# A change to a kernel

A Trainium2 kernel in Tile for eight cores. Each change is traced through the code before it is run; then its result is given, and at the end why.

## The inputs

From the reference program:

~~~python
D_MODEL = 2048
BATCH = 1
SEQ = 256
DEPTH = 1
MLA_HEADS = 8
Q_LORA = 512
KV_LORA = 512
QK_NOPE = 128
QK_ROPE = 64
V_DIM = 128
ROPE_THETA = 10000.0
Q_BLOCK = 128
DIL_HEADS = 8
DIL_DIM = 128
DIL_PATTERNS = ((128, 1), (512, 4), (2048, 16))
DIL_BLOCK = 64
N_BRANCH = 2
D_FF = -(-8 * D_MODEL // (3 * 256)) * 256
RMS_EPS = 1e-6
NEG_INF = -1e30
D_IN = Q_LORA + KV_LORA + QK_ROPE + 3 * DIL_HEADS * DIL_DIM + N_BRANCH * D_MODEL
kernel_name = "hybrid_mla_dilated_gated_encoder"
_drawn_inputs = setup_float32
def setup_float32(seed: int = 0) -> dict:
    key = jax.random.key(0)
    ks = jax.random.split(key, 22)
    def dense(k, fan_in, fan_out):
        return jax.random.normal(k, (DEPTH, fan_in, fan_out), jnp.float32) * fan_in ** -0.5
    def gain(k, n):
        return 1.0 + 0.05 * jax.random.normal(k, (DEPTH, n), jnp.float32)
    return {
        "x": jax.random.normal(ks[0], (BATCH, SEQ, D_MODEL), jnp.float32),
        "g_mix": gain(ks[1], D_MODEL),
        "w_in": dense(ks[2], D_MODEL, D_IN),
        "b_gate": 0.02 * jax.random.normal(ks[3], (DEPTH, N_BRANCH * D_MODEL), jnp.float32),
        "g_cq": gain(ks[4], Q_LORA),
        "w_uq": dense(ks[5], Q_LORA, MLA_HEADS * (QK_NOPE + QK_ROPE)),
        "g_ckv": gain(ks[6], KV_LORA),
        "w_ukv": dense(ks[7], KV_LORA, MLA_HEADS * (QK_NOPE + V_DIM)),
        "g_q_nope": gain(ks[8], QK_NOPE),
        "g_q_rope": gain(ks[9], QK_ROPE),
        "g_k_nope": gain(ks[10], QK_NOPE),
        "g_k_rope": gain(ks[11], QK_ROPE),
        "g_q_dil": gain(ks[12], DIL_DIM),
        "g_k_dil": gain(ks[13], DIL_DIM),
        "w_o_mla": dense(ks[14], MLA_HEADS * V_DIM, D_MODEL),
        "w_o_dil": dense(ks[15], DIL_HEADS * DIL_DIM, D_MODEL),
        "w_o": dense(ks[16], D_MODEL, D_MODEL),
        "g_ffn": gain(ks[17], D_MODEL),
        "w_gate_up": dense(ks[18], D_MODEL, 2 * D_FF),
        "w_down": dense(ks[19], D_FF, D_MODEL),
    }
def setup_float32(seed=0):
    import zlib
    import numpy as np
    out = dict(_drawn_inputs(seed))
    spreads = {}
    factors = {'g_mix': 3.71,
     'b_gate': 8.0,
     'g_cq': 8.0,
     'g_ckv': 8.0,
     'g_q_nope': 8.0,
     'g_q_rope': 8.0,
     'g_k_nope': 8.0,
     'g_k_rope': 8.0,
     'g_q_dil': 8.0,
     'g_k_dil': 8.0,
     'g_ffn': 7.393}
    for name, (base, spread) in spreads.items():
        noise = np.random.default_rng([zlib.crc32(name.encode()), seed]).standard_normal(out[name].shape)
        drawn = base * np.exp(spread * noise) if base else spread * noise
        out[name] = __import__('jax').numpy.asarray(drawn.astype(out[name].dtype))
    for name, factor in factors.items():
        out[name] = (out[name] * factor).astype(out[name].dtype)
    return out
def setup_inputs():
    return {k: jnp.asarray(v).astype(jnp.bfloat16) for k, v in setup_float32(0).items()}
~~~

## The kernel

This version passes the check below.

~~~python
import numpy as np
from concourse import mybir
import concourse.bass as bass
from concourse.libnrt import TRN2_NUM_CORES_PER_NODE
from concourse.replica_groups import get_cc_xor_peer_info
F32 = mybir.dt.float32
F16 = mybir.dt.float16
BF = mybir.dt.bfloat16
ACT = mybir.ActivationFunctionType
ALU = mybir.AluOpType
AX = mybir.AxisListType
EPS = 1e-6
CORES = ("core_a", "core_b", "hbm")
def input_shard_spec():
    col = (None, None, CORES)
    return {
        "w_uq": col,
        "w_ukv": col,
        "w_o_mla": col,
        "w_o_dil": col,
        "w_o": col,
        "w_down": col,
        "g_ffn": (None, CORES),
    }
def _consts():
    inv = (np.float32(10000.0) ** (-np.arange(0, 64, 2, dtype=np.float32) / np.float32(64))).astype(np.float32)
    ang = np.arange(256, dtype=np.float32)[:, None] * inv[None, :]
    cos, sin = np.cos(ang).astype(np.float32), np.sin(ang).astype(np.float32)
    rope = np.concatenate([cos, cos, -sin, sin], axis=1).reshape(2, 128, 128).transpose(1, 0, 2).reshape(128, 256).astype(np.float16)
    d = np.abs(np.arange(128)[:, None] - np.arange(384)[None, :] + 128)
    cnt = (d <= 64).astype(np.float64) + (d % 4 == 0) + (d % 16 == 0)
    bias = np.stack([
        np.where(cnt > 0, -(2.0 ** -(h + 1)) * d + np.log(np.maximum(cnt, 1)), -1e30) for h in range(8)
    ]).astype(np.float32)
    return np.eye(128, dtype=np.float16), np.ascontiguousarray(rope), np.ascontiguousarray(bias)
def kernel(tc, ins, outs):
    with tc.manual_schedule(engines={mybir.EngineType.PE, mybir.EngineType.SP, mybir.EngineType.Activation, mybir.EngineType.DVE, mybir.EngineType.Pool}):
        _kernel(tc, ins, outs)
def _kernel(tc, ins, outs):
    nc = tc.nc
    out = outs[0]
    id_np, rope_np, bias_np = _consts()
    id_d = nc.inline_tensor(id_np, name="id_tab")
    rope_d = nc.inline_tensor(rope_np, name="rope_tab")
    bias_d = nc.inline_tensor(bias_np, name="bias_tab")
    PE, V, A, G = nc.tensor, nc.vector, nc.scalar, nc.gpsimd
    with tc.sbuf_pool(name="sb", bufs=1) as sb, tc.psum_pool(name="ps", bufs=1) as pp:
        def ps(bank, shape, dt=F32):
            return pp.tile(shape, dt, name=f"ps{bank}", tag=f"b{bank}")
        SYNC = mybir.DependencyInfo(mybir.DependencyClass.Sync, mybir.DependencyReason.DATA)
        id16 = sb.tile([128, 128], F16, name="id16")
        xt = sb.tile([128, 2, 2048], BF, name="xt", tag="wo")
        xv = ins["x"][0].rearrange("(b p) c -> p b c", p=128)
        nc.sync.dma_start(out=xt[:, 0, :], in_=xv[:, 0, :])
        A.dma_start(out=id16[:], in_=id_d[:, :])
        A.dma_start(out=xt[:, 1, :], in_=xv[:, 1, :])
        vec = sb.tile([16, 128], BF, name="vec")
        vec2 = sb.tile([18, 128], BF, name="vec2")
        rows = lambda n: ins[n][0].rearrange("(a b) -> a b", b=128)
        A.dma_start(out=vec[:], in_=rows("g_mix"))
        pid = nc.sync.partition_id()
        par = V.partition_id() % 2
        own, other = par * 128, (1 - par) * 128
        G.dma_start(out=vec2[0:4, :], in_=rows("g_cq"))
        G.dma_start(out=vec2[4:8, :], in_=rows("g_ckv"))
        for i, n in enumerate(("g_q_dil", "g_k_dil", "g_q_nope", "g_k_nope")):
            G.dma_start(out=vec2[8 + i:9 + i, :], in_=rows(n))
        G.dma_start(out=vec2[12:14, :], in_=rows("g_ffn"))
        grow = sb.tile([1, 128], BF, name="grow")
        G.dma_start(out=grow[:, 0:64], in_=ins["g_q_rope"][0:1, :])
        G.dma_start(out=grow[:, 64:128], in_=ins["g_k_rope"][0:1, :])
        win = ins["w_in"][0].rearrange("(k p) c -> p k c", p=128)
        wc = sb.tile([128, 16, 128], BF, name="wc", tag="wc")
        reg = sb.tile([128, 15360], BF, name="reg")
        wqk = reg[:, 0:4096].rearrange("p (k c) -> p k c", k=8)
        wv = reg[:, 4096:6144].rearrange("p (k c) -> p k c", k=8)
        wg = reg[:, 7168:15360].rearrange("p (k s c) -> p k s c", k=16, s=2)
        wkr = sb.tile([128, 16, 8], BF, name="wkr")
        wuq = sb.tile([128, 4, 192], BF, name="wuq")
        wukv = sb.tile([128, 4, 256], BF, name="wukv")
        bias = sb.tile([128, 384], F32, name="bias")
        rope = sb.tile([128, 2, 128], F16, name="rope")
        wod = sb.tile([128, 8, 256], BF, name="wod")
        woa = sb.tile([128, 8, 256], BF, name="woa", tag="woa")
        xr = sb.tile([128, 2, 256], BF, name="xr")
        wgu0 = sb.tile([128, 16, 2, 320], BF, name="wgu0")
        wgu1 = reg[:, 0:12288].rearrange("p (k s c) -> p k s c", k=16, s=2)
        wdn = sb.tile([128, 8, 5, 256], BF, name="wdn")
        done = []
        W = 4
        def load(out, in_, after=None):
            d = nc.sync.dma_start(out=out, in_=in_)
            if len(done) >= W:
                tc.add_manual_dep(d.ins, done[-W].ins.name, SYNC, reason="queue depth")
            if after is not None:
                tc.add_manual_dep(d.ins, after.ins.name, SYNC, reason="queue order")
            done.append(d)
        def halves(n=2):
            return [slice(h * (16 // n), (h + 1) * (16 // n)) for h in range(n)]
        for ks in halves():
            load(wc[:, ks, :], win[:, ks, bass.ds(pid * 128, 128)])
        bg = ins["b_gate"][0].rearrange("(s c) -> s c", s=2)
        load(vec2[14:18, :], bg[:, bass.ds(pid * 256, 256)].rearrange("s (a b) -> s a b", b=128))
        def load_pair(dst, j, after=None):
            load(dst, win[:, bass.ds(pid % 2 * 8, 8), bass.ds(pid // 2 * 256 + (1088 + 1024 * j), 256)], after)
        def load_g(s, h, after=None):
            load(wg[:, halves()[h], s, :], win[:, halves()[h], bass.ds(pid * 256 + (4160 + 2048 * s), 256)], after)
        load_pair(wqk[:, :, 0:256], 0)
        load(wkr[:], win[:, :, bass.ds(pid * 8 + 1024, 8)])
        load_pair(wqk[:, :, 256:512], 1)
        load(wuq[:], ins["w_uq"][0].rearrange("(k p) c -> p k c", p=128))
        qkm = sb.tile([128, 4, 256], F16, name="qkm")
        epsc = sb.tile([128, 1], F32, name="epsc")
        ones = sb.tile([128, 128], F32, name="ones")
        onesb = sb.tile([128, 128], BF, name="onesb")
        warm = sb.tile([128, 512], BF, name="warm")
        V.memset(warm[:], 0.0)
        V.memset(epsc[:], EPS)
        V.memset(ones[:], 1.0)
        V.memset(onesb[:], 1.0)
        V.memset(qkm[:], 0.0)
        A.preload_act_table_set("natural_log_exp_and_others")
        idbf = sb.tile([128, 128], BF, name="idbf")
        call = sb.tile([128, 8, 128], F32, name="call")
        call16 = call[:].bitcast(F16)
        callb = call[:].bitcast(BF)
        cst = sb.tile([128, 8, 18], F32, name="cst")
        stall = sb.tile([128, 8, 2], F32, name="stall")
        oall = [sb.tile([128, 8, 256], BF, name=f"oall{i}") for i in range(2)]
        zall = [sb.tile([128, 8, 256], BF, name=f"zall{i}") for i in range(2)]
        h2 = sb.tile([128, 2, 8, 256], BF, name="h2")
        a5 = sb.tile([128, 8, 256], BF, name="a5")
        o2 = sb.tile([64, 8, 256], BF, name="o2")
        rqk = sb.tile([128, 2, 2, 128], F16, name="rqk")
        rv = sb.tile([128, 2, 128], F16, name="rv")
        h2all = [h2[:, i] for i in range(2)]
        aall = [oall[0][:], oall[1][:], zall[0][:], zall[1][:], callb, a5[0:64]]
        outall = [h2[:, i] for i in range(2)]
        stages = [call, cst, stall, *oall, *zall, h2, a5, o2, rqk, rv]
        with tc.collective(replica_groups=[list(range(8))], shared_outs=[d[:] for d in stages], sems=20) as cc:
            nsem = [0]
            def gather(dst, src):
                sem = cc.sems[nsem[0]]
                nsem[0] += 1
                inc = cc.remote_dma_broadcast_einops(dst, src, remote_sem=sem, repeat="R p f -> S p R f")
                cc.wait_inc(sem, inc, acquire=[dst])
            def swap(dst, src):
                sem = cc.sems[nsem[0]]
                nsem[0] += 1
                for arm in tc.SwitchCoreId([mybir.EngineType.Pool], n=TRN2_NUM_CORES_PER_NODE):
                    peer = get_cc_xor_peer_info(arm.logical, 1, node_id_4=arm.node_id_4)
                    cc.remote_dma(dst, src, remote_sem=sem, pid=peer.peer_pid, routing_id=peer.peer_routing_id, dma_engine_mask=peer.peer_dma_mask)
                cc.wait_inc(sem, 16, acquire=[dst])
            def keep_warm(bank, n):
                p = ps(bank, [128, 512])
                for _ in range(n):
                    PE.matmul(p[:], warm[:, 0:128], warm[:], start=True, stop=True)
            keep_warm(6, 10)
            hT = sb.tile([128, 16, 256], F16, name="hT")
            sx = sb.tile([128, 2, 2], F32, name="sx")
            rx = sb.tile([128, 2], F32, name="rx")
            dg = sb.tile([128, 2, 128], F16, name="dg")
            jka = sb.tile([128, 1024], BF, name="jka", tag="jka")
            jkv = sb.tile([128, 1152], BF, name="jkv", tag="jkv")
            def squares(tb, n):
                A.activation(jka[:, 0:n], xt[:, tb, 0:n], ACT.Square, accum_out=sx[:, tb, 0:1])
                V.scalar_tensor_tensor(jkv[:, 0:2048 - n], xt[:, tb, n:2048], 1.0, xt[:, tb, n:2048], ALU.mult, ALU.mult, accum_out=sx[:, tb, 1:2])
            def diag(tb):
                V.scalar_tensor_tensor(rx[:, tb:tb + 1], sx[:, tb, 0:1], 2048 * EPS, sx[:, tb, 1:2], ALU.add, ALU.add)
                A.activation(rx[:, tb:tb + 1], rx[:, tb:tb + 1], ACT.Ln, scale=1.0 / 2048)
                A.activation(rx[:, tb:tb + 1], rx[:, tb:tb + 1], ACT.Exp, scale=-0.5)
                A.mul(dg[:, tb, :], id16[:], rx[:, tb:tb + 1])
            def turn(tb, q, on_v):
                ts = slice(tb * 128, (tb + 1) * 128)
                p_x = ps(tb * 4 + q, [128, 4, 128])
                for j in range(4):
                    k = q * 4 + j
                    PE.matmul(p_x[:, j, :], xt[:, tb, k * 128:(k + 1) * 128], dg[:, tb, :], start=True, stop=True)
                if on_v:
                    V.tensor_tensor(hT[:, q * 4:q * 4 + 4, ts], p_x[:], gm[:, q * 4:q * 4 + 4].unsqueeze(2).broadcast_to([128, 4, 128]), ALU.mult)
                else:
                    for j in range(4):
                        k = q * 4 + j
                        A.mul(hT[:, k, ts], p_x[:, j, :], gm[:, k:k + 1])
            squares(0, 1024)
            diag(0)
            V.tensor_copy(idbf[:], id16[:])
            p_v = ps(7, [128, 16], BF)
            PE.transpose(p_v[:], vec[:], idbf[0:16, 0:16])
            gm = sb.tile([128, 16], F32, name="gm")
            squares(1, 960)
            V.tensor_copy(gm[:], p_v[:])
            diag(1)
            turn(0, 0, True)
            turn(0, 1, False)
            turn(0, 2, True)
            turn(0, 3, False)
            keep_warm(6, 4)
            turn(1, 0, True)
            turn(1, 1, False)
            turn(1, 2, True)
            turn(1, 3, True)
            def hsta(k, tb):
                return hT[:, k, tb * 128:(tb + 1) * 128]
            p_c = ps(0, [128, 256])
            arrive = [(0, 0), (0, 2), (0, 1), (1, 0), (1, 2), (0, 3), (1, 3), (1, 1)]
            for i, (tb, q) in enumerate(arrive):
                for k in range(4 * q, 4 * q + 4):
                    PE.matmul(p_c[:, tb * 128:(tb + 1) * 128], wc[:, k, :], hsta(k, tb), start=i == 0 and k == 4 * q, stop=i == 7 and k == 4 * q + 3)
            p_s = ps(1, [128, 18])
            p_v2 = ps(7, [128, 18], BF)
            PE.transpose(p_v2[:], vec2[:], idbf[0:18, 0:18])
            vT = sb.tile([128, 18], F32, name="vT")
            p_gr = ps(6, [128, 128])
            PE.matmul(p_gr[:], onesb[0:1, :], grow[:], start=True, stop=True)
            for tb in range(2):
                for k in range(16):
                    PE.matmul(p_s[:, 2 + 8 * tb:10 + 8 * tb], hsta(k, tb), wkr[:, k, :], start=k == 0, stop=k == 15)
            pay = sb.tile([128, 128], F32, name="pay")
            pay16 = pay[:].bitcast(F16)
            csq = sb.tile([128, 256], BF, name="csq")
            hown = sb.tile([128, 8, 256], F16, name="hown")
            V.tensor_copy(hown[:], hT[:, bass.ds(par * 8, 8), :])
            pay_i = V.tensor_copy(pay16, p_c[:])
            gather(call[:], pay[:])
            A.activation(csq[:], pay16, ACT.Square)
            for tb in range(2):
                PE.matmul(p_s[:, tb:tb + 1], csq[:, tb * 128:(tb + 1) * 128], onesb[:, 0:1], start=True, stop=True)
            pst = sb.tile([128, 18], F32, name="pst")
            pi = V.tensor_copy(pst[:], p_s[:])
            gather(cst[:], pst[:])
            load(wukv[:], ins["w_ukv"][0].rearrange("(k p) c -> p k c", p=128), pay_i)
            V.tensor_copy(vT[:], p_v2[:])
            gr = sb.tile([128, 2, 64], F32, name="gr")
            A.copy(gr[:], p_gr[:].rearrange("p (a b) -> p a b", a=2))
            hb = sb.tile([128, 4], F32, name="hb")
            V.tensor_scalar(hb[:], vT[:, 14:18], 0.5, None, ALU.mult)
            gg = sb.tile([128, 2], F32, name="gg")
            V.tensor_tensor(gg[:], vT[:, 8:12:2], vT[:, 9:12:2], ALU.mult)
            wuq16 = sb.tile([128, 4, 192], F16, name="wuq16")
            wukv16 = sb.tile([128, 4, 256], F16, name="wukv16")
            def fold(k):
                V.tensor_scalar(wuq16[:, k, 0:64], wuq[:, k, 128:192], vT[:, k:k + 1], None, ALU.mult)
                V.tensor_scalar(wuq16[:, k, 64:192], wuq[:, k, 0:128], vT[:, k:k + 1], None, ALU.mult)
                V.tensor_scalar(wukv16[:, k, :], wukv[:, k, :], vT[:, 4 + k:5 + k], None, ALU.mult)
            fold(0)
            p_qk = [ps(2 + tb, [128, 2, 256]) for tb in range(2)]
            p_vd = ps(0, [128, 2, 256])
            pqk = sb.tile([128, 2, 2, 128], F16, name="pqk")
            pv_ = sb.tile([128, 2, 128], F16, name="pv_")
            def mm_qk(j):
                for tb in range(2):
                    for k in range(8):
                        PE.matmul(p_qk[tb][:, j, :], hown[:, k, tb * 128:(tb + 1) * 128], wqk[:, k, j * 256:(j + 1) * 256], start=j == 0 and k == 0, stop=j == 1 and k == 7)
            mm_qk(0)
            for k in range(1, 4):
                fold(k)
            mm_qk(1)
            load(rope[:], rope_d[:, :].rearrange("p (b f) -> p b f", b=2), pay_i)
            load_pair(wv[:], 2, pi)
            load_g(0, 0)
            ropeg = sb.tile([128, 4, 128], F32, name="ropeg")
            for i in range(2):
                for lo, hi, g0 in ((0, 64, 0), (64, 96, 32), (96, 128, 0)):
                    G.tensor_tensor(ropeg[:, 2 * i:2 * i + 2, lo:hi], rope[:, :, lo:hi], gr[:, i:i + 1, g0:g0 + hi - lo].broadcast_to([128, 2, hi - lo]), ALU.mult)
            p_m = [ps(4 + tb, [128, 448]) for tb in range(2)]
            for tb in range(2):
                for k in range(4):
                    PE.matmul(p_m[tb][:, 0:192], call16[:, k, tb * 128:(tb + 1) * 128], wuq16[:, k, :], start=k == 0, stop=k == 3)
                for k in range(4):
                    PE.matmul(p_m[tb][:, 192:448], call16[:, 4 + k, tb * 128:(tb + 1) * 128], wukv16[:, k, :], start=k == 0, stop=k == 3)
            for tb in range(2):
                for k in range(8):
                    PE.matmul(p_vd[:, tb, :], hown[:, k, tb * 128:(tb + 1) * 128], wv[:, k, :], start=k == 0, stop=k == 7)
            ms = sb.tile([128, 10], F32, name="ms")
            rm = sb.tile([128, 10], F32, name="rm")
            rn = sb.tile([128, 4, 64], F32, name="rn")
            t1 = sb.tile([128, 4, 64], F32, name="ro1")
            t2 = sb.tile([128, 4, 64], F32, name="ro2")
            vm = sb.tile([128, 2, 128], BF, name="vm")
            sqr = sb.tile([128, 2, 64], F32, name="sqr")
            mc = sb.tile([128, 2, 2], F32, name="mc")
            sqm = sb.tile([128, 2, 320], F32, name="sqm", tag="jka")
            kr = cst[:, :, 2:18].rearrange("p r (b j) -> p b r j", b=2)
            def rope_mix(i):
                ii = slice(i, i + 2)
                V.tensor_tensor(t1[:, ii], rn[:, ii], ropeg[:, ii, 0:64], ALU.mult)
                V.tensor_tensor(t2[:, ii, 0:32], rn[:, ii, 32:64], ropeg[:, ii, 64:96], ALU.mult)
                V.tensor_tensor(t2[:, ii, 32:64], rn[:, ii, 0:32], ropeg[:, ii, 96:128], ALU.mult)
                V.tensor_tensor(qkm[:, ii, 128:192], t1[:, ii], t2[:, ii], ALU.add)
            for tb in range(2):
                A.activation(sqr[:, tb, :].rearrange("p (r j) -> p r j", r=8), kr[:, tb], ACT.Square, scale=64.0 ** -0.5)
            V.tensor_reduce(mc[:], cst[:, :, 0:2].rearrange("p (g r) b -> p g b r", g=2), AX.X, ALU.add)
            V.tensor_reduce(ms[:, 8:10], sqr[:], AX.X, ALU.add)
            A.activation(rm[:, 8:10], ms[:, 8:10], ACT.Ln, bias=epsc[:])
            A.activation(rm[:, 8:10], rm[:, 8:10], ACT.Exp, scale=-0.5)
            mc2 = sb.tile([128, 2, 2], F32, name="mc2")
            V.tensor_scalar(mc2[:], mc[:], 1.0 / 512, EPS, ALU.mult, ALU.add)
            eq = sb.tile([128, 2, 3], F32, name="eq")
            for i, g in enumerate((1, 0, 0)):
                V.tensor_scalar(eq[:, :, i], mc2[:, g, :], EPS, None, ALU.mult)
            V.tensor_copy(ms[:, 6:8], mc2[:, 1, :])
            def m_squares(tb):
                A.activation(sqm[:, tb, 64:320], p_m[tb][:, 64:320], ACT.Square, scale=128.0 ** -0.5)
                A.activation(sqm[:, tb, 0:64], p_m[tb][:, 0:64], ACT.Square, scale=64.0 ** -0.5)
            def m_sums(tb):
                V.tensor_reduce(ms[:, 3 * tb + 1:3 * tb + 3], sqm[:, tb, 64:320].rearrange("p (a b) -> p a b", a=2), AX.X, ALU.add)
                V.tensor_reduce(ms[:, 3 * tb:3 * tb + 1], sqm[:, tb, 0:64], AX.X, ALU.add)
            for tb in range(2):
                pqi = V.tensor_copy(pqk[:, tb], p_qk[tb][:, :, bass.ds(other, 128)])
            swap(rqk[:], pqk[:])
            load_g(0, 1, pqi)
            load(bias[:], bias_d[bass.ds(pid, 1), :, :].rearrange("o p f -> p (o f)"))
            load_g(1, 0)
            load_g(1, 1)
            load(wod[:], ins["w_o_dil"][0].rearrange("(k p) c -> p k c", p=128))
            load(woa[:], ins["w_o_mla"][0].rearrange("(k p) c -> p k c", p=128))
            gpid = G.partition_id()
            G.tensor_copy(xr[:], xt[:, :, bass.ds(gpid * 256, 256)])
            m_squares(0)
            for tb in range(2):
                V.tensor_scalar(rn[:, 2 + tb, :].rearrange("p (r j) -> p r j", r=8), kr[:, tb], rm[:, 8 + tb:9 + tb], None, ALU.mult)
            rope_mix(2)
            m_sums(0)
            m_squares(1)
            m_sums(1)
            msv = ms[:, 0:6].rearrange("p (b i) -> p b i", b=2)
            V.tensor_tensor(msv[:, :, 0:2], msv[:, :, 0:2], eq[:, :, 1:3], ALU.add)
            V.tensor_tensor(ms[:, 2:6:3], ms[:, 2:6:3], eq[:, :, 0], ALU.add)
            A.activation(rm[:, 0:8], ms[:, 0:8], ACT.Ln)
            A.activation(rm[:, 0:8], rm[:, 0:8], ACT.Exp, scale=-0.5)
            qkd = sb.tile([128, 2, 2, 128], F16, name="qkd")
            kd = sb.tile([128, 2, 128], F16, name="kd")
            vd = sb.tile([128, 2, 128], BF, name="vd")
            md = sb.tile([128, 2, 2], F32, name="md")
            rd = sb.tile([128, 2, 2], F32, name="rd")
            sqd = sb.tile([128, 2, 2, 128], F32, name="sqd", tag="wc")
            rqs = sb.tile([128, 2], F32, name="rqs")
            def d_stats(j):
                for tb in range(2):
                    A.activation(sqd[:, tb, j, :], qkd[:, tb, j, :], ACT.Square, scale=128.0 ** -0.5, accum_out=md[:, j, tb:tb + 1])
                A.activation(rd[:, j, :], md[:, j, :], ACT.Ln, bias=epsc[:])
                A.activation(rd[:, j, :], rd[:, j, :], ACT.Exp, scale=-0.5)
            for tb in range(2):
                V.tensor_tensor(qkd[:, tb], p_qk[tb][:, :, bass.ds(own, 128)], rqk[:, tb], ALU.add)
            d_stats(1)
            V.tensor_scalar(qkm[:, 0, 0:128], p_m[0][:, 64:192], rm[:, 1:2], None, ALU.mult)
            A.mul(qkm[:, 1, 0:128], p_m[1][:, 64:192], rm[:, 4:5])
            V.tensor_scalar(rn[:, 0, :], p_m[0][:, 0:64], rm[:, 0:1], None, ALU.mult)
            for tb in range(2):
                V.tensor_scalar(kd[:, tb, :], qkd[:, tb, 1, :], rd[:, 1, tb:tb + 1], None, ALU.mult)
            V.tensor_scalar(rn[:, 1, :], p_m[1][:, 0:64], rm[:, 3:4], None, ALU.mult)
            for tb in range(2):
                A.mul(qkm[:, 2 + tb, 0:128], p_m[tb][:, 192:320], rm[:, 2 + 3 * tb:3 + 3 * tb])
            V.tensor_copy(pv_[:], p_vd[:, :, bass.ds(other, 128)])
            swap(rv[:], pv_[:])
            vown = sb.tile([128, 2, 128], F16, name="vown")
            V.tensor_copy(vown[:], p_vd[:, :, bass.ds(own, 128)])
            G.tensor_tensor(vd[:], vown[:], rv[:], ALU.add)
            rope_mix(0)
            for tb in range(2):
                A.mul(vm[:, tb, :], p_m[tb][:, 320:448], rm[:, 6 + tb:7 + tb])
            d_stats(0)
            gt = sb.tile([128, 2, 2, 256], F32, name="gt")
            gorder = [(0, 0), (0, 1), (1, 0), (1, 1)]
            p_gt = {}
            def gate(i, lo, hi):
                s, ct = gorder[i]
                if lo == 0:
                    p_gt[i] = ps((1, 0, 2)[i], [128, 256])
                for k in range(lo, hi):
                    PE.matmul(p_gt[i][:], wg[:, k, s, ct * 128:(ct + 1) * 128], hT[:, k, :], start=k == 0, stop=k == 15)
            def gate_out(i, func):
                s, ct = gorder[i]
                A.activation(gt[:, s, ct, :], p_gt[i][:], func, scale=0.5, bias=hb[:, 2 * s + ct:2 * s + ct + 1])
            p_mt = [ps(7, [128, 2, 256], F16), ps(6, [128, 2, 256], F16)]
            def mtr(i, h):
                for tb in range(2):
                    PE.transpose(p_mt[h][:, i, tb * 128:(tb + 1) * 128], qkm[:, 2 * i + tb, h * 128:(h + 1) * 128], id16[:])
            mT = sb.tile([128, 2, 2, 256], F16, name="mT")
            prm = sb.tile([128, 2, 256], F16, name="prm")
            prd = sb.tile([128, 2, 256], F16, name="prd")
            td = sb.tile([128, 2, 256], F32, name="td", tag="jkv")
            sm = sb.tile([128, 4, 4], F32, name="sm")
            scm = 192.0 ** -0.5
            gate(0, 0, 10)
            p_dt = ps(2, [128, 2, 256], F16)
            for tb in range(2):
                PE.transpose(p_dt[:, 0, tb * 128:(tb + 1) * 128], qkd[:, tb, 0, :], id16[:])
            for tb in range(2):
                PE.transpose(p_dt[:, 1, tb * 128:(tb + 1) * 128], kd[:, tb, :], id16[:])
            dT = sb.tile([128, 2, 256], F16, name="dT")
            V.tensor_scalar(dT[:, 0, :], p_dt[:, 0, :], gg[:, 0:1], None, ALU.mult)
            V.tensor_copy(dT[:, 1, :], p_dt[:, 1, :])
            V.tensor_scalar(rqs[:], rd[:, 0, :], 128.0 ** -0.5, None, ALU.mult)
            gate(0, 10, 16)
            mtr(0, 0)
            mtr(1, 0)
            gate(1, 0, 4)
            mtr(0, 1)
            mtr(1, 1)
            p_sd = ps(3, [128, 2, 256])
            for qb in range(2):
                PE.matmul(p_sd[:, qb, :], dT[:, 0, qb * 128:(qb + 1) * 128], dT[:, 1, :], start=True, stop=True)
            A.mul(mT[:, 0, 0, :], p_mt[0][:, 0, :], gg[:, 1:2])
            A.copy(mT[:, 0, 1, :], p_mt[0][:, 1, :])
            V.tensor_copy(mT[:, 1, :, :], p_mt[1][:])
            for qb in range(2):
                V.scalar_tensor_tensor(td[:, qb, :], p_sd[:, qb, :], rqs[:, qb:qb + 1], bias[:, 128 - 128 * qb:384 - 128 * qb], ALU.mult, ALU.add)
                V.tensor_reduce(sm[:, 1, 2 + qb:3 + qb], td[:, qb, :], AX.X, ALU.max, negate=True)
                A.activation(prd[:, qb, :], td[:, qb, :], ACT.Exp, bias=sm[:, 1, 2 + qb:3 + qb], accum_out=sm[:, 2, 2 + qb:3 + qb])
            gate(1, 4, 8)
            p_ms = [ps(4 + qb, [128, 256]) for qb in range(2)]
            for qb in range(2):
                for h in range(2):
                    PE.matmul(p_ms[qb][:], mT[:, h, 0, qb * 128:(qb + 1) * 128], mT[:, h, 1, :], start=h == 0, stop=h == 1)
            def m_softmax(qb):
                V.tensor_reduce(sm[:, 0, qb:qb + 1], p_ms[qb][:], AX.X, ALU.max)
                V.tensor_scalar(sm[:, 1, qb:qb + 1], sm[:, 0, qb:qb + 1], -scm, None, ALU.mult)
                A.activation(prm[:, qb, :], p_ms[qb][:], ACT.Exp, bias=sm[:, 1, qb:qb + 1], scale=scm, accum_out=sm[:, 2, qb:qb + 1])
            m_softmax(0)
            V.reciprocal(sm[:, 3, 2:4], sm[:, 2, 2:4])
            for qb in range(2):
                V.tensor_scalar(prd[:, qb, :], prd[:, qb, :], sm[:, 3, 2 + qb:3 + qb], None, ALU.mult)
            m_softmax(1)
            def ptr(pr, banks, name, eng):
                pT = sb.tile([128, 2, 256], F16, name=f"pT_{name}")
                for kb in range(2):
                    p_pt = ps(banks[kb], [128, 256], F16)
                    for qb in range(2):
                        PE.transpose(p_pt[:, qb * 128:(qb + 1) * 128], pr[:, qb, kb * 128:(kb + 1) * 128], id16[:])
                    if eng == "a":
                        A.copy(pT[:, kb, :], p_pt[:])
                    else:
                        V.tensor_copy(pT[:, kb, :], p_pt[:])
                return pT
            def pv(pT, v, bank, dst, eng):
                p_o = ps(bank, [128, 256])
                for kb in range(2):
                    PE.matmul(p_o[:], v[:, kb, :], pT[:, kb, :], start=kb == 0, stop=kb == 1)
                return A.copy(dst, p_o[:]) if eng == "a" else V.tensor_copy(dst, p_o[:])
            oa = sb.tile([128, 256], BF, name="oa")
            ob = sb.tile([128, 256], BF, name="ob")
            gate(1, 8, 16)
            gate(2, 0, 8)
            pTd = ptr(prd, (3, 7), "d", "v")
            gate(2, 8, 11)
            obi = pv(pTd, vd, 6, ob[:], "a")
            gather(oall[1][:], ob[:])
            V.reciprocal(sm[:, 3, 0:2], sm[:, 2, 0:2])
            for qb in range(2):
                V.tensor_scalar(prm[:, qb, :], prm[:, qb, :], sm[:, 3, qb:qb + 1], None, ALU.mult)
            A.preload_act_table_set("exp_and_others")
            gate(2, 11, 13)
            pTm = ptr(prm, (4, 5), "m", "v")
            gate(2, 13, 16)
            oai = pv(pTm, vm, 7, oa[:], "v")
            gather(oall[0][:], oa[:])
            gate_out(0, ACT.Tanh)
            gate_out(1, ACT.Tanh)
            gate_out(2, ACT.Tanh)
            p_xr = ps(3, [128, 2, 256], BF)
            for ct in range(2):
                for tb in range(2):
                    PE.transpose(p_xr[:, ct, tb * 128:(tb + 1) * 128], xr[:, tb, ct * 128:(ct + 1) * 128], idbf[:])
            xT = sb.tile([128, 2, 256], F32, name="xT")
            A.copy(xT[:], p_xr[:])
            wo = sb.tile([128, 16, 256], BF, name="wo", tag="wo")
            wo_d = ins["w_o"][0].rearrange("(k p) c -> p k c", p=128)
            for ks in halves():
                load(wo[:, ks, :], wo_d[:, ks, :])
            wgu_d = ins["w_gate_up"][0].rearrange("(k p) c -> p k c", p=128)
            CH = [slice(4 * c, 4 * c + 4) for c in range(4)]
            def load_gu0(c, s, after):
                load(wgu0[:, CH[c], s, :], wgu_d[:, CH[c], bass.ds(pid * 704 + 5632 * s, 320)], after)
            def load_gu1(c, after):
                for s in range(2):
                    load(wgu1[:, CH[c], s, :], wgu_d[:, CH[c], bass.ds(pid * 704 + (320 + 5632 * s), 384)], after)
            T = [slice(0, 128), slice(128, 256)]
            xTg = sb.tile([128, 2, 256], F32, name="xTg")
            gfh = sb.tile([128, 2], F32, name="gfh")
            V.tensor_scalar(gfh[:], vT[:, 12:14], 0.5, None, ALU.mult)
            for ct in range(2):
                V.tensor_scalar(xTg[:, ct, :], xT[:, ct, :], vT[:, 12 + ct:13 + ct], None, ALU.mult)
            zi = {}
            def gate3(tb):
                p = ps((5, 1)[tb], [128, 256])
                for k in range(16):
                    PE.matmul(p[:, T[tb]], wg[:, k, 1, 128:256], hT[:, k, T[tb]], start=k == 0, stop=k == 15)
                A.activation(gt[:, 1, 1, T[tb]], p[:, T[tb]], ACT.Tanh, scale=0.5, bias=hb[:, 3:4])
            def y_z(tb):
                p = ps(6 + tb, [128, 2, 128])
                for ct in range(2):
                    for h in range(8):
                        PE.matmul(p[:, ct, :], wod[:, h, ct * 128:(ct + 1) * 128], oall[1][:, h, T[tb]], start=h == 0, stop=h == 7)
                zb = sb.tile([128, 2, 128], F32, name=f"zb{tb}", tag="tmp", bufs=6)
                V.scalar_tensor_tensor(zb[:], gt[:, 1, :, T[tb]], 1.0, p[:], ALU.add, ALU.mult)
                za = sb.tile([128, 2, 128], F32, name=f"za{tb}", tag="tmp", bufs=6)
                z = sb.tile([128, 2, 128], BF, name=f"z{tb}")
                for ct in range(2):
                    p = ps(((4, 3), (0, 5))[tb][ct], [128, 128])
                    for h in range(8):
                        PE.matmul(p[:], woa[:, h, ct * 128:(ct + 1) * 128], oall[0][:, h, T[tb]], start=h == 0, stop=h == 7)
                    V.scalar_tensor_tensor(za[:, ct, :], gt[:, 0, ct, T[tb]], 1.0, p[:], ALU.add, ALU.mult)
                    zi[tb] = V.tensor_tensor(z[:, ct, :], za[:, ct, :], zb[:, ct, :], ALU.add)
                gather(zall[tb][:], z[:].rearrange("p c t -> p (c t)"))
            wdn2 = sb.tile([128, 4, 256], BF, name="wdn2", tag="wc")
            FF = [0, 128, 320, 448, 576]
            wdn_d = ins["w_down"][0].rearrange("(r f) c -> f r c", r=8)
            def load_dn(i, parts, after=None):
                for r in parts:
                    load(wdn[:, r, i, :], wdn_d[FF[i]:FF[i] + 128, r], after)
            load_gu0(0, 0, oai)
            load_gu0(0, 1, oai)
            for e in range(2):
                load(wdn2[64 * e:64 * e + 64], wdn_d[256:320, e::2], oai)
            gate3(0)
            y_z(0)
            load_gu0(1, 0, zi[0])
            load_dn(0, (slice(0, 4),), zi[0])
            gate3(1)
            y_z(1)
            x1 = sb.tile([128, 2, 256], F32, name="x1")
            x1q = sb.tile([128, 2, 256], BF, name="x1q", tag="jkv")
            p_st = ps(1, [128, 2])
            p_w = {}
            hgi = {}
            def w_o(tb):
                hg = sb.tile([128, 2, 128], BF, name=f"hg{tb}")
                for ct in range(2):
                    p = p_w[tb, ct] = ps(((2, 4), (3, 0))[tb][ct], [128, 128])
                    for k in range(16):
                        PE.matmul(p[:], wo[:, k, ct * 128:(ct + 1) * 128], zall[tb][:, k // 2, T[k % 2]], start=k == 0, stop=k == 15)
                    hgi[tb] = V.scalar_tensor_tensor(hg[:, ct, :], p[:], gfh[:, ct:ct + 1], xTg[:, ct, T[tb]], ALU.mult, ALU.add)
                gather(h2all[tb], hg[:].rearrange("p c t -> p (c t)"))
            w_o(0)
            load_gu0(1, 1, zi[1])
            load_gu0(2, 0, hgi[0])
            w_o(1)
            load_gu0(2, 1, hgi[1])
            for g in range(2):
                load_gu0(3, g, hgi[1])
            for tb in range(2):
                for ct in range(2):
                    V.scalar_tensor_tensor(x1[:, ct, T[tb]], p_w[tb, ct][:], 0.5, xT[:, ct, T[tb]], ALU.mult, ALU.add)
                A.activation(x1q[:, :, T[tb]], x1[:, :, T[tb]], ACT.Square)
            st = sb.tile([128, 2], F32, name="st")
            def stats():
                for tb in range(2):
                    for ct in range(2):
                        PE.matmul(p_st[:, tb:tb + 1], x1q[:, ct, T[tb]], onesb[:, 0:1], start=ct == 0, stop=ct == 1)
                sti = V.tensor_copy(st[:], p_st[:])
                gather(stall[:], st[:])
                for c in range(4):
                    load_gu1(c, sti)
            def gu_mm(p, w, c, tb=None):
                for k in range(4 * c, 4 * c + 4):
                    if tb is None:
                        PE.matmul(p[:].rearrange("p (b t) -> p b t", b=2), w(k), h2[:, :, k // 2, T[k % 2]], start=k == 0, stop=k == 15)
                    else:
                        PE.matmul(p[:, T[tb]], w(k), h2[:, tb, k // 2, T[k % 2]], start=k == 0 and tb == 0, stop=False)
            def w0(i, s):
                return lambda k: wgu0[:, k, s, i * 128:(i + 1) * 128]
            def w1(i, s):
                return lambda k: wgu1[:, k, s, i * 128:(i + 1) * 128]
            pt = [ps(b, [128, 256]) for b in (5, 6, 7, 4)]
            def first(c, tb=None):
                for j in (0, 2, 1, 3):
                    gu_mm(pt[j], w0(j // 2, j % 2), c, tb)
            first(0, 0)
            first(1, 0)
            stats()
            first(0, 1)
            first(1, 1)
            first(2)
            first(3)
            ss = sb.tile([128, 2], F32, name="ss")
            V.tensor_reduce(ss[:], stall[:].rearrange("p r b -> p b r"), AX.X, ALU.add)
            ss2 = sb.tile([128, 2], F32, name="ss2")
            V.tensor_scalar(ss2[:], ss[:], 1.0 / 2048, EPS, ALU.mult, ALU.add)
            rs = sb.tile([128, 2], F32, name="rs")
            seed = sb.tile([128, 2], mybir.dt.int32, name="seed")
            y2 = sb.tile([128, 2], F32, name="y2")
            V.tensor_scalar(seed[:], ss2[:].bitcast(mybir.dt.int32), 1, None, ALU.arith_shift_right)
            V.tensor_scalar(rs[:].bitcast(mybir.dt.int32), seed[:], -1, 0x5F3759DF, ALU.mult, ALU.add)
            for _ in range(4):
                V.tensor_tensor(y2[:], rs[:], rs[:], ALU.mult)
                V.scalar_tensor_tensor(y2[:], ss2[:], -0.5, y2[:], ALU.mult, ALU.mult)
                V.scalar_tensor_tensor(rs[:], y2[:], 1.5, rs[:], ALU.add, ALU.mult)
            rb = sb.tile([128, 2, 2, 128], BF, name="rb")
            for tb in range(2):
                V.tensor_scalar(rb[:, 0, tb, :], ones[:], rs[:, tb:tb + 1], None, ALU.mult)
                V.scalar_tensor_tensor(rb[:, 1, tb, :], ones[:], rs[:, tb:tb + 1], rb[:, 0, tb, :], ALU.mult, ALU.subtract)
            wgu5 = sb.tile([128, 16, 128], BF, name="wgu5", tag="woa")
            for h in range(4):
                for s in range(2):
                    G.tensor_copy(wgu5[:, h * 4:(h + 1) * 4, s * 64:(s + 1) * 64], wgu0[:, h * 4:(h + 1) * 4, s, 256:320])
            for i in range(5):
                load_dn(i, (slice(4, 8),) if i == 0 else (slice(0, 8),))
            def act_piece(i, gp, up, n):
                vv = sb.tile([128, 256], F32, name=f"vv{i}", tag="tmp", bufs=6)
                th = sb.tile([128, 256], F32, name=f"th{i}", tag="tmp", bufs=6)
                uu = sb.tile([128, 256], F32, name=f"uu{i}", tag="tmp", bufs=6)
                ac = sb.tile([n, 256], BF, name=f"ac{i}")
                V.tensor_tensor(vv[0:n, :], gp, R[0:n, :], ALU.mult)
                A.activation(th[0:n, :], vv[0:n, :], ACT.Tanh, scale=0.5)
                V.tensor_tensor(uu[0:n, :], up, R[0:n, :] if n == 128 else R[64:128, :], ALU.mult)
                V.scalar_tensor_tensor(th[0:n, :], th[0:n, :], 1.0, vv[0:n, :], ALU.add, ALU.mult)
                V.tensor_tensor(ac[:], th[0:n, :], uu[0:n, :], ALU.mult)
                gather(aall[i], ac[:])
            pm = ps(3, [128, 256])
            for c in range(4):
                gu_mm(pm, lambda k: wgu5[:, k, :], c)
                if c == 2:
                    p_R = ps(1, [128, 256])
                    for tb in range(2):
                        for j in range(2):
                            PE.matmul(p_R[:, tb * 128:(tb + 1) * 128], rb[:, j, tb, :], idbf[:], start=j == 0, stop=j == 1)
                    R = sb.tile([128, 256], F32, name="R")
                    A.copy(R[:], p_R[:])
            for i in range(2):
                act_piece(i, pt[2 * i][:], pt[2 * i + 1][:], 128)
            act_piece(5, pm[0:64, :], pm[64:128, :], 64)
            pt = [ps(b, [128, 256]) for b in (0, 1, 2, 5, 6, 4)]
            for c in range(4):
                for j in range(6):
                    gu_mm(pt[j], w1(j // 2, j % 2), c)
            for i in range(3):
                act_piece(2 + i, pt[2 * i][:], pt[2 * i + 1][:], 128)
            G.tensor_copy(a5[64:128, 0::2, :], a5[0:64, 1::2, :])
            SEG = [(0, 128), (128, 64), (192, 64)]
            DB = [(7, 3), (0, 1), (2, 5)]
            p_d = {}
            def down(g, pieces):
                t0, n = SEG[g]
                for i in pieces:
                    w, a = (wdn[:, :, i, :], aall[i]) if i < 5 else (wdn2[:], a5[:, 0::2, :])
                    for ct in range(2):
                        if i == 0:
                            p_d[g, ct] = ps(DB[g][ct], [128, n])
                        last = 4 if i == 5 else 8
                        for r in range(last):
                            PE.matmul(p_d[g, ct][:], w[:, r, ct * 128:(ct + 1) * 128], a[:, r, t0:t0 + n], start=i == 0 and r == 0, stop=i == 4 and r == 7)
            foT = {}
            def add_x(g):
                t0, n = SEG[g]
                foT[g] = sb.tile([128, 2, n], BF, name=f"foT{g}")
                for ct in range(2):
                    V.scalar_tensor_tensor(foT[g][:, ct, :], p_d[g, ct][:], 0.5, x1[:, ct, t0:t0 + n], ALU.mult, ALU.add)
            def emit(g, dst):
                t0, n = SEG[g]
                p = ps((6, 4, 6)[g], [n, 256], BF)
                for ct in range(2):
                    PE.transpose(p[:, ct * 128:(ct + 1) * 128], foT[g][:, ct, :], idbf[:])
                fo = sb.tile([n, 256], BF, name=f"fo{g}")
                f = V.tensor_copy(fo[:], p[:])
                gather(dst, fo[:])
                return f
            def store(eng, g, src, lo, hi, after=None):
                t0 = SEG[g][0]
                d = eng.dma_start(out=out[0, t0 + lo:t0 + hi, :], in_=src[lo:hi].rearrange("p r f -> p (r f)"))
                if after is not None:
                    tc.add_manual_dep(d.ins, after.ins.name, SYNC, reason="queue order")
            for g in range(3):
                down(g, (0, 1))
            down(0, (5, 2, 3, 4))
            add_x(0)
            down(1, (5, 2))
            emit(0, h2[:, 0])
            store(nc.sync, 0, h2[:, 0], 0, 64)
            down(1, (3, 4))
            add_x(1)
            down(2, (5, 2))
            emit(1, h2[0:64, 1])
            down(2, (3, 4))
            add_x(2)
            last = emit(2, o2[:])
            store(nc.sync, 0, h2[:, 0], 64, 128, last)
            store(A, 1, h2[0:64, 1], 0, 64, last)
            store(nc.sync, 2, o2[:], 0, 32)
            store(A, 2, o2[:], 32, 64)
~~~

## The check

Each version is built for the chip and then run in the instruction-level simulator with its race detector on. The run must end, and the outputs must be finite and agree with the reference within bounds. A version can fail by a data race, a semaphore race, a deadlock, NaN or inf, wrong values, a read of memory that it has not written, or a refusal by the build. The simulator fills memory that was never written with NaN and refuses most reads of bytes that still belong to an earlier tile. Tile gives a tile its slot at its first write; tiles of one tag take their slots in the order in which the code first writes them, while other ready work may be reordered; a deadlock over slots is found when the kernel is built.

## Change 1, to the kernel above

~~~diff
--- before.py
+++ after.py
@@ -242,7 +242,6 @@
             def fold(k):
                 V.tensor_scalar(wuq16[:, k, 0:64], wuq[:, k, 128:192], vT[:, k:k + 1], None, ALU.mult)
                 V.tensor_scalar(wuq16[:, k, 64:192], wuq[:, k, 0:128], vT[:, k:k + 1], None, ALU.mult)
-                V.tensor_scalar(wukv16[:, k, :], wukv[:, k, :], vT[:, 4 + k:5 + k], None, ALU.mult)
             fold(0)
             p_qk = [ps(2 + tb, [128, 2, 256]) for tb in range(2)]
             p_vd = ps(0, [128, 2, 256])
@@ -253,9 +252,26 @@
                     for k in range(8):
                         PE.matmul(p_qk[tb][:, j, :], hown[:, k, tb * 128:(tb + 1) * 128], wqk[:, k, j * 256:(j + 1) * 256], start=j == 0 and k == 0, stop=j == 1 and k == 7)
             mm_qk(0)
+            mm_qk(1)
             for k in range(1, 4):
                 fold(k)
-            mm_qk(1)
+            ms = sb.tile([128, 10], F32, name="ms")
+            rm = sb.tile([128, 10], F32, name="rm")
+            sqr = sb.tile([128, 2, 64], F32, name="sqr")
+            mc = sb.tile([128, 2, 2], F32, name="mc")
+            mc2 = sb.tile([128, 2, 2], F32, name="mc2")
+            kr = cst[:, :, 2:18].rearrange("p r (b j) -> p b r j", b=2)
+            for tb in range(2):
+                A.activation(sqr[:, tb, :].rearrange("p (r j) -> p r j", r=8), kr[:, tb], ACT.Square, scale=64.0 ** -0.5)
+            V.tensor_reduce(mc[:], cst[:, :, 0:2].rearrange("p (g r) b -> p g b r", g=2), AX.X, ALU.add)
+            V.tensor_reduce(ms[:, 8:10], sqr[:], AX.X, ALU.add)
+            A.activation(rm[:, 8:10], ms[:, 8:10], ACT.Ln, bias=epsc[:])
+            A.activation(rm[:, 8:10], rm[:, 8:10], ACT.Exp, scale=-0.5)
+            V.tensor_scalar(mc2[:], mc[:], 1.0 / 512, EPS, ALU.mult, ALU.add)
+            for k in range(4):
+                V.tensor_scalar(wukv16[:, k, :], wukv[:, k, :], vT[:, 4 + k:5 + k], None, ALU.mult)
+            for tb in range(2):
+                pqi = V.tensor_copy(pqk[:, tb], p_qk[tb][:, :, bass.ds(other, 128)])
             load(rope[:], rope_d[:, :].rearrange("p (b f) -> p b f", b=2), pay_i)
             load_pair(wv[:], 2, pi)
             load_g(0, 0)
@@ -272,30 +288,17 @@
             for tb in range(2):
                 for k in range(8):
                     PE.matmul(p_vd[:, tb, :], hown[:, k, tb * 128:(tb + 1) * 128], wv[:, k, :], start=k == 0, stop=k == 7)
-            ms = sb.tile([128, 10], F32, name="ms")
-            rm = sb.tile([128, 10], F32, name="rm")
             rn = sb.tile([128, 4, 64], F32, name="rn")
             t1 = sb.tile([128, 4, 64], F32, name="ro1")
             t2 = sb.tile([128, 4, 64], F32, name="ro2")
             vm = sb.tile([128, 2, 128], BF, name="vm")
-            sqr = sb.tile([128, 2, 64], F32, name="sqr")
-            mc = sb.tile([128, 2, 2], F32, name="mc")
             sqm = sb.tile([128, 2, 320], F32, name="sqm", tag="jka")
-            kr = cst[:, :, 2:18].rearrange("p r (b j) -> p b r j", b=2)
             def rope_mix(i):
                 ii = slice(i, i + 2)
                 V.tensor_tensor(t1[:, ii], rn[:, ii], ropeg[:, ii, 0:64], ALU.mult)
                 V.tensor_tensor(t2[:, ii, 0:32], rn[:, ii, 32:64], ropeg[:, ii, 64:96], ALU.mult)
                 V.tensor_tensor(t2[:, ii, 32:64], rn[:, ii, 0:32], ropeg[:, ii, 96:128], ALU.mult)
                 V.tensor_tensor(qkm[:, ii, 128:192], t1[:, ii], t2[:, ii], ALU.add)
-            for tb in range(2):
-                A.activation(sqr[:, tb, :].rearrange("p (r j) -> p r j", r=8), kr[:, tb], ACT.Square, scale=64.0 ** -0.5)
-            V.tensor_reduce(mc[:], cst[:, :, 0:2].rearrange("p (g r) b -> p g b r", g=2), AX.X, ALU.add)
-            V.tensor_reduce(ms[:, 8:10], sqr[:], AX.X, ALU.add)
-            A.activation(rm[:, 8:10], ms[:, 8:10], ACT.Ln, bias=epsc[:])
-            A.activation(rm[:, 8:10], rm[:, 8:10], ACT.Exp, scale=-0.5)
-            mc2 = sb.tile([128, 2, 2], F32, name="mc2")
-            V.tensor_scalar(mc2[:], mc[:], 1.0 / 512, EPS, ALU.mult, ALU.add)
             eq = sb.tile([128, 2, 3], F32, name="eq")
             for i, g in enumerate((1, 0, 0)):
                 V.tensor_scalar(eq[:, :, i], mc2[:, g, :], EPS, None, ALU.mult)
@@ -306,8 +309,6 @@
             def m_sums(tb):
                 V.tensor_reduce(ms[:, 3 * tb + 1:3 * tb + 3], sqm[:, tb, 64:320].rearrange("p (a b) -> p a b", a=2), AX.X, ALU.add)
                 V.tensor_reduce(ms[:, 3 * tb:3 * tb + 1], sqm[:, tb, 0:64], AX.X, ALU.add)
-            for tb in range(2):
-                pqi = V.tensor_copy(pqk[:, tb], p_qk[tb][:, :, bass.ds(other, 128)])
             swap(rqk[:], pqk[:])
             load_g(0, 1, pqi)
             load(bias[:], bias_d[bass.ds(pid, 1), :, :].rearrange("o p f -> p (o f)"))
@@ -323,12 +324,6 @@
             rope_mix(2)
             m_sums(0)
             m_squares(1)
-            m_sums(1)
-            msv = ms[:, 0:6].rearrange("p (b i) -> p b i", b=2)
-            V.tensor_tensor(msv[:, :, 0:2], msv[:, :, 0:2], eq[:, :, 1:3], ALU.add)
-            V.tensor_tensor(ms[:, 2:6:3], ms[:, 2:6:3], eq[:, :, 0], ALU.add)
-            A.activation(rm[:, 0:8], ms[:, 0:8], ACT.Ln)
-            A.activation(rm[:, 0:8], rm[:, 0:8], ACT.Exp, scale=-0.5)
             qkd = sb.tile([128, 2, 2, 128], F16, name="qkd")
             kd = sb.tile([128, 2, 128], F16, name="kd")
             vd = sb.tile([128, 2, 128], BF, name="vd")
@@ -344,6 +339,12 @@
             for tb in range(2):
                 V.tensor_tensor(qkd[:, tb], p_qk[tb][:, :, bass.ds(own, 128)], rqk[:, tb], ALU.add)
             d_stats(1)
+            m_sums(1)
+            msv = ms[:, 0:6].rearrange("p (b i) -> p b i", b=2)
+            V.tensor_tensor(msv[:, :, 0:2], msv[:, :, 0:2], eq[:, :, 1:3], ALU.add)
+            V.tensor_tensor(ms[:, 2:6:3], ms[:, 2:6:3], eq[:, :, 0], ALU.add)
+            A.activation(rm[:, 0:8], ms[:, 0:8], ACT.Ln)
+            A.activation(rm[:, 0:8], rm[:, 0:8], ACT.Exp, scale=-0.5)
             V.tensor_scalar(qkm[:, 0, 0:128], p_m[0][:, 64:192], rm[:, 1:2], None, ALU.mult)
             A.mul(qkm[:, 1, 0:128], p_m[1][:, 64:192], rm[:, 4:5])
             V.tensor_scalar(rn[:, 0, :], p_m[0][:, 0:64], rm[:, 0:1], None, ALU.mult)
@@ -383,7 +384,7 @@
             td = sb.tile([128, 2, 256], F32, name="td", tag="jkv")
             sm = sb.tile([128, 4, 4], F32, name="sm")
             scm = 192.0 ** -0.5
-            gate(0, 0, 10)
+            gate(0, 0, 4)
             p_dt = ps(2, [128, 2, 256], F16)
             for tb in range(2):
                 PE.transpose(p_dt[:, 0, tb * 128:(tb + 1) * 128], qkd[:, tb, 0, :], id16[:])
@@ -393,10 +394,9 @@
             V.tensor_scalar(dT[:, 0, :], p_dt[:, 0, :], gg[:, 0:1], None, ALU.mult)
             V.tensor_copy(dT[:, 1, :], p_dt[:, 1, :])
             V.tensor_scalar(rqs[:], rd[:, 0, :], 128.0 ** -0.5, None, ALU.mult)
-            gate(0, 10, 16)
+            gate(0, 4, 16)
             mtr(0, 0)
             mtr(1, 0)
-            gate(1, 0, 4)
             mtr(0, 1)
             mtr(1, 1)
             p_sd = ps(3, [128, 2, 256])
@@ -409,7 +409,7 @@
                 V.scalar_tensor_tensor(td[:, qb, :], p_sd[:, qb, :], rqs[:, qb:qb + 1], bias[:, 128 - 128 * qb:384 - 128 * qb], ALU.mult, ALU.add)
                 V.tensor_reduce(sm[:, 1, 2 + qb:3 + qb], td[:, qb, :], AX.X, ALU.max, negate=True)
                 A.activation(prd[:, qb, :], td[:, qb, :], ACT.Exp, bias=sm[:, 1, 2 + qb:3 + qb], accum_out=sm[:, 2, 2 + qb:3 + qb])
-            gate(1, 4, 8)
+            gate(1, 0, 8)
             p_ms = [ps(4 + qb, [128, 256]) for qb in range(2)]
             for qb in range(2):
                 for h in range(2):
@@ -467,8 +467,6 @@
             A.copy(xT[:], p_xr[:])
             wo = sb.tile([128, 16, 256], BF, name="wo", tag="wo")
             wo_d = ins["w_o"][0].rearrange("(k p) c -> p k c", p=128)
-            for ks in halves():
-                load(wo[:, ks, :], wo_d[:, ks, :])
             wgu_d = ins["w_gate_up"][0].rearrange("(k p) c -> p k c", p=128)
             CH = [slice(4 * c, 4 * c + 4) for c in range(4)]
             def load_gu0(c, s, after):
@@ -510,14 +508,15 @@
             def load_dn(i, parts, after=None):
                 for r in parts:
                     load(wdn[:, r, i, :], wdn_d[FF[i]:FF[i] + 128, r], after)
+            load(wo[:, 0:8, :], wo_d[:, 0:8, :])
+            for e in range(2):
+                load(wdn2[64 * e:64 * e + 64], wdn_d[256:320, e::2], obi)
+            load(wo[:, 8:16, :], wo_d[:, 8:16, :], oai)
             load_gu0(0, 0, oai)
-            load_gu0(0, 1, oai)
-            for e in range(2):
-                load(wdn2[64 * e:64 * e + 64], wdn_d[256:320, e::2], oai)
             gate3(0)
             y_z(0)
+            load_gu0(0, 1, zi[0])
             load_gu0(1, 0, zi[0])
-            load_dn(0, (slice(0, 4),), zi[0])
             gate3(1)
             y_z(1)
             x1 = sb.tile([128, 2, 256], F32, name="x1")
@@ -596,7 +595,7 @@
                 for s in range(2):
                     G.tensor_copy(wgu5[:, h * 4:(h + 1) * 4, s * 64:(s + 1) * 64], wgu0[:, h * 4:(h + 1) * 4, s, 256:320])
             for i in range(5):
-                load_dn(i, (slice(4, 8),) if i == 0 else (slice(0, 8),))
+                load_dn(i, (slice(0, 8),))
             def act_piece(i, gp, up, n):
                 vv = sb.tile([128, 256], F32, name=f"vv{i}", tag="tmp", bufs=6)
                 th = sb.tile([128, 256], F32, name=f"th{i}", tag="tmp", bufs=6)
~~~

### Trace

1. Hunks, in order.
 - H1 takes the `wukv16` line out of `fold`.
 - H2 issues `mm_qk(1)` before `fold(1..3)`. It brings forward `ms`, `rm`, `sqr`, `mc`, `mc2`, `kr` and their statistics, then adds four `wukv16` multiplies and the `pqk` copies (PSUM banks 2, 3).
 - H3 and H4 delete the old copies of those lines.
 - H5 and H6 move `m_sums(1)`, the `eq` additions and the `rm[:, 0:8]` Ln/Exp behind `d_stats(1)`.
 - H7 to H9 recut the gate loops: gate 0 into 0-4 and 4-16 (bank 1), gate 1 into 0-8 and 8-16 (bank 0).
 - H10 and H11 move the `wo` loads (tag `wo`) after `load_dn`, make `wdn2` (tag `wc`) wait on `obi`, make the second `wo` half wait on `oai`, put `load_gu0(0, 1)` behind `zi[0]`, and drop the early half of `load_dn(0, ...)`.
 - H12 loads `wdn[:, 0:8, 0, :]` whole.

2. H1/H2: is every column of `wukv16` still written before PE reads it? The new loop runs k = 0, 1, 2, 3 and writes `wukv16[:, k, :]` from `wukv[:, k, :]` and `vT[:, 4 + k:5 + k]`, columns 4 to 7 of 18. `vT` is filled by `V.tensor_copy(vT[:], p_v2[:])` earlier on the same engine. The p_m loop stands after H2 in the code and reads k = 0..3. The shapes are those of the removed line, so all 4 x 256 columns have a writer.

3. Could the Vector queue now block itself? Its order is `fold(0)`, `fold(1..3)`, the reduce of `cst[:, :, 0:2]`, the reduce of `sqr`, `mc2`, four `wukv16`, two `pqk`. The reduce of `cst` needs every core's `gather(cst[:], pst[:])`. That gather needs `pi`, already issued ahead on Vector, and PE work placed before it. No core's `pst` depends on anything after the reduce. The `wukv` load depends on `pay_i`, also earlier, and the SP loads ahead of it wait on none of the moved lines. The chain runs forward only.

4. Scalar and Vector exchange values here: Scalar writes `sqr` for tb = 0, 1, Vector reduces into `ms[:, 8:10]`, Scalar does Ln and Exp into `rm[:, 8:10]`. Each producer stands before its consumer in the code. `epsc` was set by the early memset. `kr` is a view of `cst` and is defined before both its uses, the second being `rn[:, 2 + tb, :]`. `eq` and `V.tensor_copy(ms[:, 6:8], mc2[:, 1, :])` remain after `mc2`. No name is used before its definition.

5. The `pqk` copies read `p_qk[0]` and `p_qk[1]`. Does the earlier position read an unfinished group? `mm_qk(1)` now precedes the copies in the code, and its last matmul for each tb carries `stop=j == 1 and k == 7`. The start flag is set only at j = 0, k = 0 for each bank, so j = 1 overwrites columns 256-511 through clear bits. PE's order between `mm_qk(0)` and `mm_qk(1)` is unchanged. PE's next writes go to banks 4, 5 and 0, not to 2 or 3, so those reads cannot meet one of these next writes in the same bank. The Trainium skill's PSUM page names same bank and quadrant as the collision condition.

6. `swap(rqk[:], pqk[:])` stays after the copies and in the same place on Pool, after the `ropeg` products. Those wait on `rope` and `gr`; the rope load waits on `pay_i`. `load_g(0, 1, pqi)` still finds `pqi` bound to the tb = 1 copy. The count of gathers and swaps, hence semaphore indices, is unaltered.

7. H5/H6: Vector now does `qkd` (needs the peer's `rqk`) before `m_sums(1)`. Can that close a cycle between two cores? The peer's send depends on its `pqk`, which comes before any `qkd` on its Vector queue, so neither waits for the other's later work. On Scalar the order is `m_squares(1)`, `d_stats(1)`, `rm[:, 0:8]`. `d_stats(1)` needs `qkd`, and `m_sums(1)` needs `m_squares(1)`; both lie ahead. The first readers of `rm[:, 0:8]`, `qkm[:, 0, 0:128]` onward, follow the Exp. `ms[:, 0:8]` is complete: 0-2 from `m_sums(0)`, 3-5 from `m_sums(1)`, 6-7 from `mc2`. The `eq` additions follow both sums. The arithmetic is the same.

8. H7 to H9: gate 0 covers k = 0-3, then 4-15: 16 terms, start at 0, stop at 15. Gate 1 covers 0-7 and 8-15. `lo == 0` occurs once for each, so `ps` is called once. The transposes between the pieces of gate 0 go to bank 2, and a transpose clears bits only in its own bank. Gate 1 opens later in bank 0, after `p_vd`, whose readers `pv_` and `vown` come earlier. Between gate 1's pieces PE uses banks 3, 4, 5; bank 0's group is not disturbed. Gate 2 still takes bank 2 after `p_dt`. The order within every bank tag is kept.

9. H10/H11: is `wo` complete before `w_o(0)` reads all 16 k? `wo[:, 0:8, :]` and `wo[:, 8:16, :]` are both traced before `y_z(0)`, and the same halves are covered as by `halves()`. The slot of tag `wo` belonged to `xt`, whose last reader is the Pool copy to `xr`, issued much earlier.

10. `wdn2` follows `wc` and `sqd` in tag `wc`. Its dependency is now `obi` instead of the later `oai`; is `sqd` finished? Its last writer is `d_stats(0)` on Scalar, traced before the new load, and the release of the tile orders the load in any case. First writes still run `wc`, `sqd`, `wdn2`. Both e parts cover partitions 0-63 and 64-127.

11. Could the SP queue stop for ever? Its new order is wo first half, two `wdn2` (obi), wo second half (oai), gu0(0,0), then gu0(0,1) and gu0(1,0) on `zi[0]`. `obi` and `oai` need PE, Vector, Scalar and Pool work and the earlier gathers and swaps, using loads already issued. `zi[0]` needs `wod`, `woa`, `wg` and the gathers, none behind SP's wait. `load` waits on `done[-4]`, an older load. gu0(1,1) follows `zi[1]`, which needs no gu0. No backward edge appears.

12. All eight (c, s) pairs of `wgu0` are still loaded: (0,0), (0,1), (1,0), (1,1), (2,0), (2,1), (3,0), (3,1), each before `first` or the `wgu5` copies. H12: `wdn[:, 0:8, 0, :]` is loaded before `down(0, (0, 1))` reads r = 0..7; that replaces both former halves.

13. Weighing: no missing writer, changed sum or backward wait was found. The riskiest new access is the early read of `cst` on Vector ahead of `wukv16`; it closes because `gather(cst[:], pst[:])` with its acquire stands earlier and `pi` precedes it on Vector. The forecast is a pass, with some remaining doubt about a wait over the remote gathers.

Verdict before the run: it passes the check (chance of passing: 93 in 100).

### Result

The version passed the check.

## Why change 1 passed

A near version read memory that it had not written, or went out of bounds:

~~~text
concourse.bass_interp.WorkerFailure: Worker process crashed during simulation: 1 (exit code 1), 2 (exit code 1), 3 (exit code 1), 4 (exit code 1), 5 (exit code 1), 6 (exit code 1), 7 (exit code 1), 8 (exit code 1)
Worker 1 raised RuntimeError: Attempt to read data for psum tensor ps2_363 (id: 16) accessed memory that's potentially conflicting with
- ps2_219 (line 49, id: 5)
(The other workers' errors are in this exception's `raised`, and on stderr.)
~~~

From that version to this one:

~~~diff
--- before.py
+++ after.py
@@ -253,4 +253,5 @@
                         PE.matmul(p_qk[tb][:, j, :], hown[:, k, tb * 128:(tb + 1) * 128], wqk[:, k, j * 256:(j + 1) * 256], start=j == 0 and k == 0, stop=j == 1 and k == 7)
             mm_qk(0)
+            mm_qk(1)
             for k in range(1, 4):
                 fold(k)
@@ -272,5 +273,4 @@
             for tb in range(2):
                 pqi = V.tensor_copy(pqk[:, tb], p_qk[tb][:, :, bass.ds(other, 128)])
-            mm_qk(1)
             load(rope[:], rope_d[:, :].rearrange("p (b f) -> p b f", b=2), pay_i)
             load_pair(wv[:], 2, pi)
~~~

The easiest place to break was the early read `pqi = V.tensor_copy(pqk[:, tb], p_qk[tb][:, :, bass.ds(other, 128)])`. Its middle `:` covers j = 0 and j = 1, so with `bass.ds(other, 128)` it reads 128 of the columns 256 to 511 of each bank as well as 128 of the columns 0 to 255. Only `mm_qk(1)` writes the upper half.

In this version `mm_qk(1)` directly follows `mm_qk(0)`, ahead of the copies. The copies therefore depend on both groups of matmuls, and all 512 fp32 columns belong to `p_qk[tb]` when the copies run.

In the near version `mm_qk(1)` stood after the copies, so the j = 1 half had no writer yet. Tile orders a read behind the writes traced before it, and here `mm_qk(1)` was traced after the copies. The message reports a read of `ps2_363` conflicting with `ps2_219`. Bank 2 is `p_qk[0]`; its only earlier holder in the code is `turn(0, 2, True)`, whose `p_x` is `ps(tb * 4 + q, ...)`, also bank 2. The message names the tiles but not the instruction; the copy of tb = 0 is the only reader of `p_qk[0]` that stood before `mm_qk(1)`.

The deciding rule comes from the check as stated: most reads of bytes still belonging to an earlier tile are refused, and this copy's was. The starting kernel was protected the same way, with `mm_qk(1)` before the copies.

The trace in hindsight. The forecast was right. Step 5 decided it: it asked whether the earlier copies read an unfinished group and closed the doubt with the position of `mm_qk(1)`.

Step 8 is false in "Between gate 1's pieces PE uses banks 3, 4, 5". The `p_sd` matmuls in bank 3 come before `gate(1, 0, 8)`; only `p_ms`, banks 4 and 5, lies between it and `gate(1, 8, 16)`. Its conclusion about bank 0 still holds.

Step 13 named the `cst` read as the riskiest; the near run points to the `p_qk` read instead. The doubt over a wait on the remote gathers is settled by the simulator's pass; a chip run is not run.

To carry over. When an evacuation copy of a PSUM tile is moved earlier, list every column it reads and check that all matmul groups writing those columns stand before it in the code, not only the first group.
